# A change to a kernel

A Trainium2 kernel in Tile. Each change is traced through the code before it is run; then its result is given, and at the end why.

## The inputs

From the reference program:

~~~python
D_MODEL = 1024
BATCH = 1
SEQ = 128
DEPTH = 2
DEC_BATCH = 1
DEC_SEQ = 512
PAST_LEN = 128
GRID_W = 64
W_MIX = D_MODEL
W_RET = 3 * D_MODEL // 8
H_RET = 6
DK_RET = W_RET // H_RET
DV_RET = W_RET // H_RET
W_SSD = 3 * D_MODEL // 8
P_SSD = 64
H_SSD = W_SSD // P_SSD
N_SSD = 128
G_SSD = 2
SSD_CONV = 4
CONV_CH = W_SSD + 2 * G_SSD * N_SSD
W_LRU = W_MIX - W_RET - W_SSD
LRU_BLOCKS = 4
LRU_BW = W_LRU // LRU_BLOCKS
LRU_CONV = 4
LRU_C = 8.0
D_FF = ((8 * D_MODEL // 3 + 127) // 128) * 128
FFN_CONV = 3
CHUNK = 64
ROPE_BASE = 10000.0
EPS = 1e-6
IN_DIM = 4 * W_RET + W_SSD + CONV_CH + H_SSD + 2 * W_LRU
kernel_name = "hybrid_ret_ssd_rglru_diffusion_step"
F32 = jnp.float32
~~~

The reference program's inputs, by name, type and shape:

~~~text
x_prompt: float32 [1, 128, 1024]
x_sample: float32 [1, 512, 1024]
c: float32 [1, 1024]
c_ctx: float32 [1024]
state_ret: float32 [1, 2, 2, 6, 64, 64]
state_ssd: float32 [1, 2, 2, 6, 128, 64]
state_lru: float32 [1, 2, 2, 256]
w_ada: float32 [2, 1024, 6144]
b_ada: float32 [2, 6144]
norm1_g: float32 [2, 1024]
norm2_g: float32 [2, 1024]
w_in: float32 [2, 1024, 3334]
ret_decay: float32 [2, 2, 6]
ret_norm_g: float32 [2, 384]
ssd_conv_w: float32 [2, 4, 896]
ssd_conv_b: float32 [2, 896]
ssd_dt_bias: float32 [2, 2, 6]
ssd_a_log: float32 [2, 2, 6]
ssd_d: float32 [2, 6]
ssd_norm_g: float32 [2, 384]
lru_conv_w: float32 [2, 4, 256]
lru_conv_b: float32 [2, 256]
lru_w_a: float32 [2, 2, 4, 64, 64]
lru_b_a: float32 [2, 2, 256]
lru_w_x: float32 [2, 2, 4, 64, 64]
lru_b_x: float32 [2, 2, 256]
lru_lambda: float32 [2, 2, 256]
w_out: float32 [2, 1024, 1024]
ffn_w_up: float32 [2, 1024, 5632]
ffn_conv_w: float32 [2, 3, 5632]
ffn_conv_b: float32 [2, 5632]
ffn_w_down: float32 [2, 2816, 1024]
final_norm_g: float32 [1024]
~~~

## The kernel

This version passes the check below. Parts that the changes do not touch are left out, as marked.

~~~python
import math
from contextlib import ExitStack
import numpy as np
import concourse.bass as bass
import concourse.tile as tile
from concourse import mybir
from concourse._compat import with_exitstack
F32 = mybir.dt.float32
F32R = mybir.dt.float32r
AF = mybir.ActivationFunctionType
ALU = mybir.AluOpType
D = 1024
# ... lines 13 to 24 stand in the diff
def tcol(t):
    return slice(coff(t), coff(t) + 128)
_PSPEC = [
    ("ng", (2, 2, 8)), ("cs", (2, 7, 5)), ("cl", (2, 2, 5)), ("cf", (2, 44, 4)),
# ... lines 29 to 40 left out
class Clock:
    def __init__(self):
        self.t = {k: 0.0 for k in ("PE", "ACT", "DVE", "POOL", "SP", "DMA")}
        self.ready, self.read, self.fin, self.n_pe = {}, {}, 0.0, 0
        self.table, self.cold, self.dep = None, 0.0, 0.0
    def now(self):
        return self.t["PE"]
    def add(self, eng, cost, lat, ins, outs):
        start = max(self.t[eng], self.dep)
        self.dep = 0.0
# ... lines 51 to 67 left out
        fin = start + cost + lat
# ... lines 69 to 74 left out
        self.fin = max(self.fin, fin)
        return fin
    def free(self, n):
        return max([r[0] for r in self.read.get(n, {}).values()] + [self.ready.get(n, (0.0,))[0]])
# ... lines 79 to 86 left out
def tname(x):
    n = getattr(getattr(x, "tensor", x), "name", None)
    return n if n and not n.startswith(SHARED) else None
class Slots:
    def __init__(self, clk, real):
        self.clk, self.real, self.names = clk, real, {}
    def tile(self, shape, dt, tag=None, name=None, bufs=1, **kw):
        if tag is not None:
            kw["tag"] = tag
        t = self.real.tile(shape, dt, name=name, bufs=bufs, **kw)
        if tag is not None:
            L = self.names.setdefault(tag, [])
            L.append(tname(t))
            if len(L) > bufs and L[-1]:
                self.clk.inherit(L[-1], L[-1 - bufs])
        return t
class Engine:
    def __init__(self, clk, real, key):
        self.clk, self.real, self.key = clk, real, key
    def __getattr__(self, fn):
        real = getattr(self.real, fn)
# ... lines 108 to 123 left out
        self.clk.n = n
        c = self.clk
        ns = sum(1 for x in aps[1:] if size(x) == 1 and n > 1)
# ... lines 127 to 132 left out
            tp = kw.get("tile_position")
# ... lines 134 to 170 left out
        c.add(self.key, cost, lat, [x for x in map(tname, ins) if x], [x for x in map(tname, outs) if x])
@with_exitstack
def kernel_body(ctx: ExitStack, tc: tile.TileContext, a: dict, o: dict):
    nc = tc.nc
    clk = Clock()
    PE, ACT, DVE, POOL, SP = (Engine(clk, e, k) for e, k in (
        (nc.tensor, "PE"), (nc.scalar, "ACT"), (nc.vector, "DVE"), (nc.gpsimd, "POOL"), (nc.sync, "SP")))
    const = Slots(clk, ctx.enter_context(tc.tile_pool(name="const", bufs=1)))
    strm = Slots(clk, ctx.enter_context(tc.tile_pool(name="strm", bufs=1)))
    dram = ctx.enter_context(tc.tile_pool(name="dram", bufs=2, space=bass.MemoryType.DRAM))
    ps_mm = ctx.enter_context(tc.tile_pool(name="ps_mm", bufs=2, space=bass.MemoryType.PSUM))
    ps_at = ctx.enter_context(tc.tile_pool(name="ps_at", bufs=4, space=bass.MemoryType.PSUM))
    class Pools:
        def __init__(self):
            self.open = {}
        def enter(self, key, name, side=None):
            cm = tc.tile_pool(name=name, bufs=1, side=side, reuse_waits="tile")
            self.open[key] = (cm, Slots(clk, cm.__enter__()))
        def exit(self, key):
            cm, _ = self.open.pop(key)
            cm.__exit__(None, None, None)
        def __getitem__(self, key):
            return self.open[key][1]
    pl = Pools()
    live = {"mm": 0, "at": 0, "tok": 0}
    freed = {"mm": [], "at": [], "tok": []}
    def get(kind, n=1, keep=0):
        cap, w = {"mm": (2, 1024), "at": (4, 512), "tok": (NTOK, 384)}[kind]
        while live[kind] + n + keep > cap or sum(1 for x in freed[kind] if x > clk.now()) > cap - live[kind] - n:
            yield 1
        live[kind] += n
        for _ in range(max(0, len(freed[kind]) + live[kind] - cap)):
            freed[kind].remove(min(freed[kind]))
        pool = {"mm": ps_mm, "at": ps_at}.get(kind) or pl["tok"].real
        return [pool.tile([128, w], F32, tag=kind, name=kind, bufs=cap) for _ in range(n)]
    def rel(kind, n=1):
        live[kind] -= n
        freed[kind] += [clk.fin] * n
    def small(n, name, bufs=2):
        return const.tile([128, n], F32, tag=name, name=name, bufs=bufs)
    def f(ap):
        return ap.bitcast(F32)
# ... lines 213 to 216 left out
    threads = []
    class Thread:
        def __init__(self, gen, prio):
            self.gen, self.prio, self.wake = gen, prio, clk.now()
    def spawn(gen, prio=1):
        threads.append(Thread(gen, prio))
    def step(t):
# ... lines 224 to 242 stand in the diff
        n_pe = clk.n_pe
        t_begin, stall[0] = clk.now(), 0.0
        while True:
            run_threads()
# ... lines 247 to 253 left out
            if n > 5000:
                def where(g):
                    r = []
                    while g is not None and g.gi_frame is not None:
                        r.append(f"{g.gi_frame.f_code.co_name}:{g.gi_frame.f_lineno} " + str({k: v for k, v in g.gi_frame.f_locals.items() if k in 't d c'.split() and isinstance(v, int)}))
                        g = g.gi_yieldfrom
                    return " > ".join(r)
                print(where(gen), live)
# ... lines 262 to 309 stand in the diff
            if self.n_split <= i:
# ... lines 311 to 319 stand in the diff
    SP.dma_start(craw, a["cT"])
    cst = const.tile([128, 6, 128], F32, name="cst")
    SP.dma_start(cst, a["cst"])
    x = []
    def load_x(key, src):
        pl.enter("xp", key, side="right")
        x[:] = [pl["xp"].tile([128, D], F32, tag=f"x{t}", name="x") for t in range(5)]
        for t in range(5):
            SP.dma_start(x[t], src[t])
# ... lines 329 to 337 stand in the diff
    epsb = const.tile([128, 1], F32, name="epsb")
    DVE.memset(epsb, EPS)
    h_hi = const.tile([128, 8, NT], F32R, name="h_hi")
    h_lo = const.tile([128, 8, NT], F32R, name="h_lo")
    for hh in (h_hi, h_lo):
        DVE.memset(f(hh[:, :, 128:130]), 0.0)
    def P(name, *idx):
        off, shape = _POFF[name]
        n = int(np.prod(shape[len(idx):]))
        k = 0
        for i, d in zip(idx, shape):
            k = k * d + i
        return par[:, off + k * n: off + (k + 1) * n]
# ... lines 351 to 353 left out
        ACT.activation(e, e, AF.Exp, scale=-1.0)
# ... lines 355 to 373 left out
    def setup():
        spi, spo = small(32, "spi", 1), small(32, "spo", 1)
        o_ret, o_al = _POFF["retd"][0], _POFF["alog"][0]
        DVE.tensor_scalar(spi, par[:, o_ret:o_ret + 32], -1.0, None, ALU.mult)
        yield from softplus(spo, spi, 32)
        DVE.tensor_scalar(lg.rearrange("p a b c -> p (a b c)"), spo[:, 0:24], -1.0, None, ALU.mult)
        DVE.tensor_scalar(lam4, spo[:, 24:32], 4.0, None, ALU.mult)
        DVE.tensor_scalar(lam8, spo[:, 24:32], -8.0, None, ALU.mult)
        for l in range(2):
            for d in range(2):
                DVE.tensor_scalar(e1[:, l, :, :, d], lg[:, l, d, :].rearrange("p (j u) -> p u j", u=2), P("idx", d),
                                  None, ALU.mult)
                DVE.tensor_scalar(e2[:, l, :, d], lg[:, l, d, :], P("idx", 2 + d), None, ALU.mult)
        yield
        ACT.activation(negA, par[:, o_al:o_al + 24], AF.Exp)
        ACT.activation(e1, e1, AF.Exp)
        ACT.activation(e2, e2, AF.Exp)
        ACT.activation(g128, lg, AF.Exp, scale=128.0)
        yield
        DVE.tensor_scalar(negA, negA, -1.0, None, ALU.mult)
        DVE.tensor_scalar(e1, e1, 0.125, None, ALU.mult)
    def fm_piece(ps, w, ks, piece):
        hi, lo = w
        c0, c1 = PIECES[piece]
        for k in ks:
            for w_, h_, first, last in ((hi, h_hi, k == 0, False), (hi, h_lo, False, False), (lo, h_hi, False, k == 7)):
                PE.matmul(ps[:, 190 + c0:190 + c1], w_[:, 128 * k:128 * k + 128], h_[:, k, c0:c1], start=first, stop=last)
    def fm_job(then):
        ps, = yield from get("mm")
        w = ws.take()
        for kp in range(4):
# ... lines 405 to 411 left out
    def consume(then, ps):
        rel_ = lambda: rel("mm")
        yield from then(ps[:, 190:832], rel_)
    def fm_primed(thens):
        wps = []
        while mods.get("h", 0) & 7 != 7:
            yield
        for _ in thens:
            ps, = yield from get("mm")
            w = ws.take()
            for ks in (range(0, 4), range(4, 8)):
                fm_piece(ps, w, ks, 0)
                yield
            wps.append((w, ps))
        while mods["h"] != 31:
            yield
        mods["h"] = 0
        for (w, ps), then in zip(wps, thens):
            for ks in (range(0, 4), range(4, 8)):
                fm_piece(ps, w, ks, 1)
                if ks[0]:
                    ws.done()
                    spawn(consume(then, ps), 0)
                yield
    def can(kind, n=1, keep=0):
        cap = {"mm": 2, "at": 4}[kind]
        return live[kind] + n + keep <= cap and sum(1 for x in freed[kind] if x > clk.now()) <= cap - live[kind] - n
    def bank(spare, keep):
        while not spare:
            if can("mm"):
                p, = yield from get("mm")
                left = [2]
# ... lines 444 to 448 left out
            elif can("at", 1, keep):
                p, = yield from get("at")
                spare.append((p, lambda: rel("at")))
# ... lines 452 to 458 stand in the diff
            back()
        n = 0
        while n < len(ks):
            hi, lo = ws.take()
            m = min(2, len(ks) - n)
            for kk in range(m):
# ... lines 465 to 467 left out
                first, last = n + kk == 0, n + kk == len(ks) - 1
                s = slice(kk * ncol, (kk + 1) * ncol)
                for t in range(5):
# ... lines 471 to 478 left out
                    if t == 4 and kk == m - 1:
                        ws.done()
                    if last or t % 2:
                        yield 1
                yield 1
# ... lines 484 to 539 stand in the diff
            g = pl["gn"].tile([128, 1024], F32, tag=f"gate{st}", name="gate")
            SP.dma_start(g, mods["g", l, r][st:st + 1, :].to_broadcast([128, 1024]))
            res.append(g)
        mods["gate", l, r] = res
    def split(hi, lo, src, eng=None):
        ACT.activation(hi, src, AF.Copy)
# ... lines 546 to 552 stand in the diff
        return r
    def norm_front(t, pool):
        xn = pool.tile([128, D], F32, tag="xn", name="xn", bufs=2)
        r = rstd(t, xn)
        if pick(DVE=0.66, ACT=1.04) == "DVE":
            DVE.tensor_scalar(xn, x[t], r, None, ALU.mult)
        else:
            ACT.activation(xn, x[t], AF.Copy, scale=r)
        return xn
    def norm_thread(t, l, which):
        xn = norm_front(t, pl["gn"])
        yield 1
        pp = yield from get("at", 2)
        for k in range(8):
# ... lines 567 to 584 stand in the diff
                ACT.activation(hi, hf[:, sl, :], AF.Copy)
            else:
                DVE.tensor_copy(hi, hf[:, sl, :])
            clk.dep = clk.fin
            eng = pick(DVE=0.6, POOL=1.22)
            (DVE if eng == "DVE" else POOL).tensor_tensor(lo, hf[:, sl, :], f(hi), ALU.subtract)
            yield
# ... lines 592 to 594 left out
        tmp = pl["gn"].tile([128, 512], F32, tag="gt", name="gt", bufs=2)
        DVE.tensor_tensor(tmp[:, :n], ps, g[:, cols], ALU.mult)
        (DVE if pick(DVE=0.6, POOL=1.22) == "DVE" else POOL).tensor_tensor(x[t][:, cols], x[t][:, cols], tmp[:, :n], ALU.add)
    def conv(dst, ps, w, right, rel_):
        nt = right + 2
        ACT.activation(dst, ps, AF.Identity, scale=w[:, 1:2], bias=w[:, nt:nt + 1])
# ... lines 601 to 606 left out
    SEGS = (slice(0, 128), slice(130, NT))
    def lru(l, c, X, Y, done):
        fb = pl["fb"]
# ... lines 610 to 658 left out
            G = pl["fb"].tile([128, NT], F32, tag=tag, name="G")
# ... lines 660 to 681 left out
        ps, = yield from get("at")
# ... lines 683 to 693 left out
        pt, = yield from get("at")
# ... lines 695 to 703 left out
        dr = dram.tile([60, 128], F32, tag="cTd", name="cTd")
# ... lines 705 to 737 left out
        xs = pl["fb"].tile([128, 384], F32, tag=f"xs{t}", name="xs")
# ... lines 739 to 755 left out
        pp = yield from get("at", 2)
# ... lines 757 to 792 left out
        ps, = yield from get("at")
# ... lines 794 to 824 left out
        rel("tok", 2)
        S["y", t] = y
    def ssd_norm(l, S, t):
# ... lines 828 to 834 stand in the diff
        DVE.reciprocal(ss, ss)
        DVE.tensor_scalar(y, y, ss, None, ALU.mult)
        rel("tok")
    def ssd_fin(l, S, t):
        yt, = yield from get("tok")
        ps, = yield from get("at")
# ... lines 841 to 864 left out
        dst, t2 = yield from get("tok", 2)
# ... lines 866 to 945 left out
    def ret_out(l, R, t):
        qT, kT, v, Dm = R["q", t], R["k", t], R["v", t], R["D"]
        T3 = yield from get("tok", 4)
        pp = yield from get("at", 2)
# ... lines 950 to 955 left out
        A = [t_.rearrange("p (j i) -> p j i", j=3) for t_ in A]
# ... lines 957 to 960 left out
        if t > 0:
            while "chain" not in R:
                yield 1
            pp = yield from get("at", 2)
# ... lines 965 to 981 left out
        if t > 0:
            DVE.tensor_tensor(oo, oo, pa[:, 0:384], ALU.add)
        else:
# ... lines 985 to 991 stand in the diff
        yield
        sq = tmp
        ACT.activation(sq, oo, AF.Square)
# ... lines 995 to 997 left out
        ACT.activation(var, var, AF.Sqrt, scale=1.0 / 64.0, bias=epsb)
# ... lines 999 to 1002 left out
        ps, = yield from get("at")
# ... lines 1004 to 1016 left out
    def job(units, gen_fn):
        jobs.append(gen_fn)
        ws.desc.extend(units)
    def hook(fn):
        def g():
            fn()
            if False:
                yield
        job([], g)
    def wait(cond):
        def g():
            while not cond():
# ... lines 1029 to 1050 stand in the diff
        return h_hi
    def hl_():
        return h_lo
    def mixer_jobs(l):
# ... lines 1055 to 1060 stand in the diff
                Y.append(pl["fba"].tile([128, NT], F32, tag=f"Y{c}", name="Y"))
# ... lines 1062 to 1068 stand in the diff
                yield
                spawn(lru_run(c))
            return then
        def lru_run(c):
            while c > len(st["lru"]):
                yield
# ... lines 1075 to 1085 stand in the diff
                yield from conv(cc, ps, P("cs", l, j), 2, rel_)
                yield
                ACT.activation(cc, cc, AF.Silu)
                yield
# ... lines 1090 to 1096 stand in the diff
            ACT.activation(R["v", t], ps[:, 0:384], AF.Copy)
            ACT.activation(S["dtr"][:, t, :], ps[:, 384:390], AF.Copy)
            yield
            st["v"] = st.get("v", 0) + 1
# ... lines 1101 to 1158 left out
        wait(lambda: "done" in S)
# ... lines 1160 to 1167 left out
        wait(lambda: len(st["lru"]) == 2)
        for c in range(2):
            add_fm(a["wfm"][l, 9 + c], lru_gate_then(Y, c, st))
        wait(lambda: st.get("G") == 2)
# ... lines 1172 to 1197 left out
            yield from ret_out(l, R, t)
        def spawn_ret():
            for t in range(5):
                spawn(ret_run(t))
# ... lines 1202 to 1209 stand in the diff
            def o_then(t, ps, hf=hf):
                add_gated(t, l, 1, slice(512 * hf, 512 * hf + 512), ps)
                if False:
                    yield
            add_sweep([a["wout"][l, hf, u] for u in range(3)], (6, 7, 3, 4, 5), 512, hh_, hl_, o_then)
        def part2():
            us = [ws.take() for _ in range(3)]
            for t in range(5):
# ... lines 1218 to 1220 left out
                for hf in range(2):
                    for k in range(3):
                        hi, lo = us[k]
                        s = slice(512 * hf, 512 * hf + 512)
                        PE.matmul(ps[:, s], h_hi[:, k, tcol(t)], hi[:, s], start=(k == 0), stop=False)
                        PE.matmul(ps[:, s], h_hi[:, k, tcol(t)], lo[:, s], start=False, stop=False)
                        PE.matmul(ps[:, s], h_lo[:, k, tcol(t)], hi[:, s], start=False, stop=(k == 2))
                if t == 4:
# ... lines 1229 to 1234 stand in the diff
            rel("tok", 2)
            freed["tok"].clear()
            pl.exit("fba")
            pl.exit("tok")
        hook(end)
    def lru_gate_then(Y, c, st):
        def then(ps, rel_):
# ... lines 1242 to 1245 left out
    def tile_end(t, ps, l, r, which):
        for hf in range(2):
            add_gated(t, l, r, slice(512 * hf, 512 * hf + 512), ps[:, 512 * hf:512 * hf + 512])
        rel("mm")
        yield
        if which == 0:
            SP.dma_start(x_dram[t], x[t])
        if which is not None:
            yield from norm_thread(t, l + (1 if which == 0 else 0), which)
        else:
            y = pl["gn"].tile([128, D], F32, tag="xn", name="yout", bufs=2)
            r = rstd(t, y)
            DVE.scalar_tensor_tensor(y, x[t], r, mods["fg"], ALU.mult, ALU.mult)
# ... lines 1259 to 1264 stand in the diff
                cc = pl["ffn"].tile([128, NT], F32, tag=f"cv{half}", name="cv", bufs=2)
                yield from conv(cc, ps, P("cf", l, 22 * half + j), 1, rel_)
                cur["cv", j, half] = cc
# ... lines 1268 to 1280 left out
        def begin_group(g0, g1):
            def fn():
                tag = "b" if g1 - g0 == 2 else "a"
                cur["act", g0] = [pl["ffn"].tile([128, g1 - g0, NT], F32R, tag=f"{tag}_{nm}", name=nm,
                                                 padded_shape=[128, 2 if tag == "b" else 8, NT]) for nm in ("act_hi", "act_lo")]
            return fn
        def up(g0, g1):
            hook(begin_group(g0, g1))
            j0 = g0
            if g0 == 0:
                job([W(a["wup"][l, 0]), W(a["wup"][l, 22])], lambda: fm_primed([up_then(0, 0, 0), up_then(0, 0, 1)]))
                hook(lambda: load_gate(l, 2))
                j0 = 1
# ... lines 1294 to 1296 left out
        def down(g0, g1):
            for hf in range(2):
                def d_then(t, ps, hf=hf):
                    add_gated(t, l, 2, slice(512 * hf, 512 * hf + 512), ps)
                    if False:
# ... lines 1302 to 1308 stand in the diff
                a_hi, a_lo = cur["act", g0]
                for t in range(5):
                    while ("done", g0 + 1) not in cur:
                        yield 1
                    ps, = yield from get("mm")
                    for hf in range(2):
                        hi, lo = us[hf]
                        s = slice(512 * hf, 512 * hf + 512)
                        for k in range(2):
                            w = slice(512 * k, 512 * k + 512)
                            PE.matmul(ps[:, s], a_hi[:, k, tcol(t)], hi[:, w], start=(k == 0), stop=False)
                            PE.matmul(ps[:, s], a_hi[:, k, tcol(t)], lo[:, w], start=False, stop=False)
                            PE.matmul(ps[:, s], a_lo[:, k, tcol(t)], hi[:, w], start=False, stop=(k == 1))
                    if t == 4:
# ... lines 1323 to 1329 stand in the diff
                up(*GROUPS[-1])
# ... lines 1331 to 1377 stand in the diff
                    SP.dma_start(fg, a["fng"].to_broadcast([128, D]))
                    mods["fg"] = fg
            ffn_jobs(l)
            if l == 1:
                jobs.insert(len(jobs) - 3, None)
        jobs[jobs.index(None)] = None
# ... lines 1384 to 1395 left out
def _layout(inp):
    g = {k: np.asarray(v) for k, v in inp.items()}
    f32 = np.float32
    A = {}
    A["xin"] = np.concatenate([g["x_prompt"][0], g["x_sample"][0]], 0).reshape(5, 128, 1024)
    A["cT"] = np.stack([g["c_ctx"], g["c"][0]], -1).reshape(8, 128, 2).transpose(1, 0, 2)
    A["w_ada"] = g["w_ada"]
    b = g["b_ada"].reshape(2, 3, 4, 1, 512)
# ... lines 1404 to 1409 stand in the diff
    def tmaj(m):
        n = m.shape[-1]
        return m.reshape(2, -1, 2, 128, n).transpose(0, 1, 3, 2, 4).reshape(2, -1, 128, 2 * n)
# ... lines 1413 to 1425 left out
    wl = np.zeros((2, 2, 128, 2, 2, 128), f32)
    for kind, nm in enumerate(("lru_w_a", "lru_w_x")):
# ... lines 1428 to 1434 left out
    ss = g["state_ssd"][0].reshape(2, 2, 2, 3, 128, 64)
# ... lines 1436 to 1442 left out
    def feat(m):
        return np.moveaxis(m.reshape(m.shape[:-1] + (-1, 128)), -1, 0)
# ... lines 1445 to 1466 left out
    tok = np.arange(512)
# ... lines 1468 to 1471 left out
    st = np.stack([-sin, sin], 2).reshape(512, 64)
# ... lines 1473 to 1475 left out
def kernel(**inputs):
# ... lines 1477 to 1479 left out
    A = _layout(inputs)
    arrays, ins, outs = {}, {}, {}
    for name, v in A.items():
        arrays[f"in_{name}"] = v
        ins[name] = nc.dram_tensor(f"in_{name}", v.shape, mybir.dt.from_np(v.dtype), kind="ExternalInput").ap()
    for name, shape in _OUTS.items():
        outs[name] = nc.dram_tensor(f"out_{name}", shape, F32, kind="ExternalOutput").ap()
# ... lines 1487 to 1496 left out
~~~

## The check

Each version is built for the chip and then run in the instruction-level simulator with its race detector on. The run must end, and the outputs must be finite and agree with the reference within bounds. A version can fail by a data race, a semaphore race, a deadlock, NaN or inf, wrong values, a read of memory that it has not written, or a refusal by the build. The simulator fills memory that was never written with NaN and refuses most reads of bytes that still belong to an earlier tile. Tile gives a tile its slot at its first write; tiles of one tag take their slots in the order in which the code first writes them, while other ready work may be reordered; a deadlock over slots is found when the kernel is built.

## Change 1, to the kernel above

~~~diff
--- before.py
+++ after.py
@@ -13,12 +13,14 @@
 NT = 642
 EPS = 1e-6
 GROUPS = ((0, 8), (8, 16), (16, 20), (20, 22))
-NRAW, NSPLIT, LOOK = 4, 3, 2
-NTOK = 34
+NRAW, NSPLIT, LOOK = 2, 3, 2
+NADA, NSTART, CAP = 2, 10, 2
+NTOK = 33
 BACKLOG = 5.0
 SLACK = 1.0
-LOBIAS = 2.0
+LOBIAS = 1.0
 PLAG = 0.0
+PBONUS = 2.0
 PIECES = ((0, 322), (322, 642))
 def coff(t):
     return 0 if t == 0 else 130 + 128 * (t - 1)
@@ -224,19 +226,22 @@
         clk.fin = 0.0
         try:
             pe = next(t.gen)
-            t.wake = (clk.fin or clk.now() + 0.1) - (0 if pe else SLACK)
+            t.wake = clk.fin - (0 if pe else SLACK) if clk.fin else clk.now() + 0.1
         except StopIteration:
             threads.remove(t)
     def run_threads():
         for prio in (0, 1):
-            for t in [t for t in threads if t.prio == prio]:
-                if t.wake > clk.now():
-                    continue
-                if prio and max(clk.t["DVE"], clk.t["ACT"], clk.t["POOL"] - PLAG) > clk.now() + BACKLOG:
-                    continue
+            while True:
+                ready = [t for t in threads if t.prio <= prio and t.wake <= clk.now()]
+                if not ready:
+                    break
+                t = min(ready, key=lambda t: t.wake - PBONUS * (1 - t.prio))
+                if t.prio and max(clk.t["DVE"], clk.t["ACT"], clk.t["POOL"] - PLAG) > clk.now() + BACKLOG:
+                    break
                 step(t)
             if prio == 0:
                 ws.pump()
+                ada.pump()
     stall = [0.0]
     def run(gen):
         n = 0
@@ -262,48 +267,41 @@
                 for t in threads:
                     print("   ", t.prio, round(t.wake - clk.now(), 2), where(t.gen))
                 raise SystemExit
-            if n:
+            if n and not ada.run():
                 clk.t["PE"] += 0.1
                 stall[0] += 0.1
     def pick(**cost):
         return min(cost, key=lambda e: max(clk.t[e], clk.now() - 1.0) + cost[e])
+    def slot_free(tag, bufs):
+        L = strm.names.get(tag, [])
+        return clk.free(L[-bufs]) if len(L) >= bufs else 0.0
     class Stream:
         def __init__(self):
-            self.desc, self.got = [], {}
-            self.n_dma = self.n_split = self.n_take = self.n_done = self.n_free = 0
-        def slot(self, tag, bufs):
-            L = strm.names.get(tag, [])
-            return clk.free(L[-bufs]) if len(L) >= bufs else 0.0
+            self.desc, self.got, self.on = [], {}, False
+            self.n_dma = self.n_split = self.n_take = self.n_done = 0
         def pump(self, force=False):
-            while True:
-                i = self.n_split
-                if i < self.n_dma and sum(1 for d in self.desc[self.n_take:i] if d[2]) < LOOK:
-                    src, n, split = self.desc[i]
-                    if split and self.live() < NSPLIT and (force or self.slot("wh", NSPLIT) <= clk.now() and clk.free(tname(self.got[i])) <= clk.now() + 0.5):
-                        raw = self.got[i]
-                        hi = strm.tile([128, 1024], F32R, tag="wh", name="wh", bufs=NSPLIT)
-                        lo = strm.tile([128, 1024], F32R, tag="wl", name="wl", bufs=NSPLIT)
-                        ACT.activation(hi[:, :n], raw[:, :n], AF.Copy)
-                        eng = DVE if pick(DVE=n / 960 + LOBIAS, POOL=n / 460) == "DVE" else POOL
-                        eng.tensor_tensor(lo[:, :n], raw[:, :n], f(hi[:, :n]), ALU.subtract)
-                        self.got[i] = (hi, lo)
-                        self.n_split += 1
-                        self.n_free += 1
-                        continue
-                    if not split:
-                        self.n_split += 1
-                        continue
+            while self.on:
+                now, i = clk.now(), self.n_split
+                if i < min(self.n_dma, self.n_take + LOOK, self.n_done + NSPLIT) and (
+                        force or slot_free("wh", NSPLIT) <= now and clk.free(tname(self.got[i])) <= now + 0.5):
+                    raw, n = self.got[i], self.desc[i][1]
+                    hi = strm.tile([128, 1024], F32R, tag="wh", name="wh", bufs=NSPLIT)
+                    lo = strm.tile([128, 1024], F32R, tag="wl", name="wl", bufs=NSPLIT)
+                    ACT.activation(hi[:, :n], raw[:, :n], AF.Copy)
+                    eng = DVE if pick(DVE=n / 960 + LOBIAS, POOL=n / 460) == "DVE" else POOL
+                    eng.tensor_tensor(lo[:, :n], raw[:, :n], f(hi[:, :n]), ALU.subtract)
+                    self.got[i] = (hi, lo)
+                    self.n_split += 1
+                    continue
                 i = self.n_dma
-                if i < len(self.desc) and i < self.n_free + NRAW and (force or self.slot("raw", NRAW) <= clk.now() + 0.5):
-                    src, n, split = self.desc[i]
+                if i < min(len(self.desc), self.n_split + NRAW) and (force or slot_free("raw", NRAW) <= now + 0.5):
+                    src, n = self.desc[i]
                     t = strm.tile([128, 1024], F32, tag="raw", name="raw", bufs=NRAW)
                     SP.dma_start(t[:, :n], src)
                     self.got[i] = t
                     self.n_dma += 1
                     continue
                 return
-        def live(self):
-            return sum(1 for i in range(self.n_done, self.n_split) if self.desc[i][2])
         def take(self):
             i = self.n_take
             self.n_take += 1
@@ -311,9 +309,6 @@
                 self.pump(True)
             return self.got.pop(i)
         def done(self, n=1):
-            for i in range(self.n_done, self.n_done + n):
-                if not self.desc[i][2]:
-                    self.n_free += 1
             self.n_done += n
     ws = Stream()
     craw = const.tile([128, 8, 2], F32, name="craw")
@@ -329,9 +324,7 @@
     x_dram = dram.tile([5, 128, D], F32, tag="xd", name="xd", bufs=1)
     load_x("xp_start", a["xin"])
     par = const.tile([128, NPAR], F32, name="par")
-    SP.dma_start(par, a["par"])
     rope = const.tile([128, 4, 2, 64], F32, name="rope")
-    SP.dma_start(rope, a["rope"])
     ident, Lm, Um, P1, P2, ones = (cst[:, i, :] for i in range(6))
     csil = const.tile([128, 8, 32], F32, name="csil")
     DVE.memset(csil, 0.0)
@@ -452,7 +445,7 @@
             else:
                 yield 1
         return spare.pop(0)
-    def sweep_job(ks, ncol, ah, al, then, ready=None, keep=1):
+    def sweep_job(ks, ncol, ah, al, then, ready=None, keep=2):
         outs, spare = [], []
         def finish(t, ps, back):
             yield from then(t, ps)
@@ -484,56 +477,84 @@
             n += m
         if spare:
             spare[0][1]()
-    ada = {}
     mods = {}
-    def ada_job(l, r, k):
-        if k == 0:
-            rows = const.tile([128, 512], F32, tag="rows", name="rows")
-            SP.dma_start(rows, a["bada"][l, r])
+    class Ada:
+        def __init__(self):
+            self.units = [(l, r, k, hf) for l, r in ((0, 1), (0, 2), (1, 0), (1, 1), (1, 2)) for k in range(8)
+                          for hf in range(2)]
+            self.n_dma = self.n_run = 0
+            self.got, self.busy = [], False
+        def pump(self):
+            while (self.n_dma < min(len(self.units), self.n_run + NADA) and self.n_dma < self.limit
+                   and slot_free("araw", NADA) <= clk.now() + 0.5):
+                l, r, k, hf = self.units[self.n_dma]
+                t = strm.tile([128, 1024], F32, tag="araw", name="araw", bufs=NADA)
+                c = 2048 * r + 1024 * hf
+                SP.dma_start(t, a["w_ada"][l, 128 * k:128 * k + 128, c:c + 1024])
+                self.got.append(t)
+                self.n_dma += 1
+        limit = 0
+        def left(self, due):
+            return max(0, 16 * (1 + ((0, 1), (0, 2), (1, 0), (1, 1), (1, 2)).index(due)) - self.n_run)
+        def run(self):
+            if not self.got or clk.ready[tname(self.got[0])][0] > clk.now():
+                return False
+            l, r, k, hf = self.units[self.n_run]
+            if k == 0 and hf == 0:
+                if self.busy or not can("at", 1, 2):
+                    return False
+                self.busy = True
+                self.rows = const.tile([128, 512], F32, tag="rows", name="rows")
+                SP.dma_start(self.rows, a["bada"][l, r])
+                self.ps, = now_(get("at"))
+            raw = self.got.pop(0)
+            for j in (2 * hf, 2 * hf + 1):
+                PE.matmul(self.ps[32 * j:32 * j + 32, :], csil[:, k, :], raw[:, 512 * (j % 2):512 * (j % 2) + 512],
+                          start=(k == 0), stop=(k == 7), tile_position=(0, 32 * j))
+            self.n_run += 1
+            if k == 7 and hf == 1:
+                spawn(self.finish(l, r, self.ps, self.rows))
+            return True
+        def finish(self, l, r, ps, rows):
+            DVE.tensor_tensor(rows, rows, ps, ALU.add)
+            rel("at")
+            yield 1
+            if r > 0:
+                j0 = 0 if r == 1 else 2
+                dr = dram.tile([2, 1024], F32, tag="grow", name="grow", bufs=4)
+                for jj in range(2):
+                    p = 32 * (j0 + jj)
+                    SP.dma_start(dr[:, 512 * jj:512 * jj + 512], rows[p:p + 2, :])
+                mods["g", l, r] = dr
             pt, = yield from get("at")
-            ada[l, r] = (pt, rows)
-        ps, rows = ada[l, r]
-        raws = [ws.take() for _ in range(2)]
-        for j in range(4):
-            PE.matmul(ps[32 * j:32 * j + 32, :], csil[:, k, :], raws[j // 2][:, 512 * (j % 2):512 * (j % 2) + 512],
-                      start=(k == 0), stop=(k == 7), tile_position=(0, 32 * j))
-        ws.done(2)
-        if k == 7:
-            spawn(ada_fin(l, r, ps, rows))
-    def ada_fin(l, r, ps, rows):
-        DVE.tensor_tensor(rows, rows, ps, ALU.add)
-        rel("at")
-        yield 1
-        if r > 0:
-            j0 = 0 if r == 1 else 2
-            dr = dram.tile([2, 1024], F32, tag="grow", name="grow", bufs=4)
-            for jj in range(2):
-                p = 32 * (j0 + jj)
-                SP.dma_start(dr[:, 512 * jj:512 * jj + 512], rows[p:p + 2, :])
-            mods["g", l, r] = dr
-        pt, = yield from get("at")
-        for q in range(4):
-            PE.transpose(pt[:, 128 * q:128 * q + 128], rows[:, 128 * q:128 * q + 128], ident)
-        yield
-        v = pt.rearrange("p (q j s) -> p q j s", q=4, j=4)
-        def cols(j0, name):
-            m = const.tile([128, 8, 2], F32, tag=name, name=name)
-            for jj in range(2):
-                DVE.tensor_copy(m[:, 4 * jj:4 * jj + 4, :], v[:, :, j0 + jj, 0:2])
-            return m
-        def scale(j0, which):
-            s = cols(j0, f"s{which}")
-            DVE.tensor_scalar(s, s, 1.0, None, ALU.add)
-            DVE.tensor_tensor(s, s, P("ng", l, which).unsqueeze(2).to_broadcast([128, 8, 2]), ALU.mult)
-            mods["s", l, which] = s
-        if r == 0:
-            mods["sh", l, 0] = cols(0, "sh0")
-            scale(2, 0)
-        elif r == 1:
-            mods["sh", l, 1] = cols(2, "sh1")
-        else:
-            scale(0, 1)
-        rel("at")
+            for q in range(4):
+                PE.transpose(pt[:, 128 * q:128 * q + 128], rows[:, 128 * q:128 * q + 128], ident)
+            yield
+            v = pt.rearrange("p (q j s) -> p q j s", q=4, j=4)
+            which = 0 if r == 0 else 1
+            if r < 2:
+                sh = mods["sh", l, which] = const.tile([128, 8, 2], F32, tag=f"sh{which}", name="sh")
+                for jj in range(2):
+                    DVE.tensor_copy(sh[:, 4 * jj:4 * jj + 4, :], v[:, :, 2 * r + jj, 0:2])
+            if r != 1:
+                s = const.tile([128, 8, 2], F32, tag=f"s{which}", name="s")
+                for jj in range(2):
+                    DVE.tensor_scalar(s[:, 4 * jj:4 * jj + 4, :], v[:, :, (2 if r == 0 else 0) + jj, 0:2], 1.0, None, ALU.add)
+                DVE.tensor_tensor(s, s, P("ng", l, which).unsqueeze(2).to_broadcast([128, 8, 2]), ALU.mult)
+                mods["s", l, which] = s
+            rel("at")
+            self.busy = False
+    ada = Ada()
+    def now_(gen):
+        try:
+            next(gen)
+        except StopIteration as e:
+            return e.value
+        raise AssertionError
+    def need(due):
+        while ada.left(due) or ada.busy:
+            if ada.left(due) == 0 or not ada.run():
+                yield 1
     def load_gate(l, r):
         res = []
         for st in range(2):
@@ -546,7 +567,7 @@
         clk.dep = clk.fin
         (eng or DVE).tensor_tensor(lo, src, f(hi), ALU.subtract)
     def rstd(t, junk):
-        ss, r = small(1, "ss", 4), small(1, "rs", 4)
+        ss, r = small(1, "ss", 6), small(1, "rs", 6)
         ACT.activation(junk, x[t], AF.Square, accum_out=ss)
         ACT.activation(ss, ss, AF.Sqrt, scale=1.0 / D, bias=epsb)
         DVE.reciprocal(r, ss)
@@ -567,18 +588,17 @@
             PE.transpose(pp[k // 4][:, 128 * (k % 4):128 * (k % 4) + 128], xn[:, 128 * k:128 * k + 128], ident)
         yield
         hf = pl["gn"].tile([128, 8, 128], F32, tag="hf", name="hf", bufs=2)
-        yield from modulate(hf, lambda k: pp[k // 4][:, 128 * (k % 4):128 * (k % 4) + 128], t, l, which, True)
+        yield from modulate(hf, lambda k: pp[k // 4][:, 128 * (k % 4):128 * (k % 4) + 128], t, l, which)
         mods["h"] = mods.get("h", 0) | 1 << t
-    def modulate(hf, src, t, l, which, psum):
+    def modulate(hf, src, t, l, which):
         s, sh, st = mods["s", l, which], mods["sh", l, which], 0 if t == 0 else 1
         for e in range(2):
             for k in range(4 * e, 4 * e + 4):
-                if pick(DVE=0.32 if psum else 0.26, ACT=0.35) == "ACT":
+                if pick(DVE=0.32, ACT=0.35) == "ACT":
                     ACT.activation(hf[:, k, :], src(k), AF.Identity, scale=s[:, k, st:st + 1], bias=sh[:, k, st:st + 1])
                 else:
                     DVE.tensor_scalar(hf[:, k, :], src(k), s[:, k, st:st + 1], sh[:, k, st:st + 1], ALU.mult, ALU.add)
-            if psum:
-                rel("at")
+            rel("at")
             sl = slice(4 * e, 4 * e + 4)
             hi, lo = h_hi[:, sl, tcol(t)], h_lo[:, sl, tcol(t)]
             if pick(ACT=0.52, DVE=0.34) == "ACT":
@@ -828,7 +848,7 @@
         y, z = S["y", t], S["z", t]
         DVE.tensor_tensor(y, y, z, ALU.mult)
         yield
-        ss = small(1, "yss", 2)
+        ss = small(1, "yss", 6)
         ACT.activation(z, y, AF.Square, accum_out=ss)
         ACT.activation(ss, ss, AF.Sqrt, scale=1.0 / 384.0, bias=epsb)
         yield
@@ -985,7 +1005,7 @@
             DVE.tensor_copy(oo, pa[:, 0:384])
         rel("at")
         rel("tok", 5)
-        mu, var = small(6, "mu", 2), small(6, "var", 2)
+        mu, var = small(6, "mu", 6), small(6, "var", 6)
         DVE.tensor_reduce(mu, o3, mybir.AxisListType.X, ALU.add)
         DVE.tensor_scalar(mu, mu, 1.0 / 64.0, None, ALU.mult)
         DVE.tensor_tensor(o3, o3, per_head(mu, 6), ALU.subtract)
@@ -1029,22 +1049,29 @@
                 yield
         job([], g)
     def W(src):
-        return (src, 1024, True)
-    def ada_units(l, r, k):
-        return [(a["w_ada"][l, 128 * k:128 * k + 128, 2048 * r + 1024 * hf:2048 * r + 1024 * hf + 1024], 1024, False)
-                for hf in range(2)]
-    def add_ada(l, r, k):
-        job(ada_units(l, r, k), lambda: ada_job(l, r, k))
-    backlog = []
+        return (src, 1024)
+    phase = {"n": 0, "due": None}
     def bg():
-        if backlog:
-            add_ada(*backlog.pop(0))
+        if phase["due"] is None:
+            return
+        phase["n"] += 1
+        p, i = phase, phase["n"]
+        def g():
+            while ada.left(p["due"]) > CAP * (p["n"] - i) and ada.run():
+                if False:
+                    yield
+        job([], g)
+    def begin_phase(due):
+        nonlocal phase
+        phase = {"n": 0, "due": due}
+        if due is not None:
+            hook(lambda: setattr(ada, "limit", ada.n_run + ada.left(due)))
     def add_fm(src, then):
         job([W(src)], lambda: fm_job(then))
         bg()
     def add_sweep(srcs, ks, ncol, ah, al, then, **kw):
         ns = [ncol * min(2, len(ks) - 2 * i) for i in range(len(srcs))]
-        job([(s[:, :n], n, True) for s, n in zip(srcs, ns)],
+        job([(s[:, :n], n) for s, n in zip(srcs, ns)],
             lambda: sweep_job(ks, ncol, ah(), al(), then, **kw))
         bg()
     def hh_():
@@ -1055,6 +1082,10 @@
         S, R, X, Y, Gs = {}, {}, [], [], []
         st = {}
         def begin():
+            if l == 0:
+                pl.exit("st")
+                pl.exit("xp")
+                mods["started"] = 8
             pl.enter("tok", f"tok{l}")
             pl.enter("fba", f"fba{l}")
             for c in range(2):
@@ -1062,7 +1093,8 @@
                 X.append(pl["fba"].tile([128, NT], F32, tag=f"A{c}", name="X"))
             R["v"] = None
             S["dtr"] = small(30, "dtr", 1).rearrange("p (t h) -> p t h", t=5)
-        hook(begin)
+        if l:
+            hook(begin)
         def xl_then(c):
             def then(ps, rel_):
                 yield from conv(X[c], ps, P("cl", l, c), 2, rel_)
@@ -1075,11 +1107,13 @@
             yield from lru(l, c, X[c], Y[c], st["lru"])
         def xbc_then(n, j):
             def then(ps, rel_):
-                if "fb" not in pl.open:
-                    while mods["h"] != 0:
+                while "fb" not in pl.open:
+                    if mods["h"] != 0 or l == 0 and mods.get("started") != 8:
                         yield
-                    pl.exit("gn")
-                    pl.exit("xp")
+                        continue
+                    for key in ("st", "gn", "xp"):
+                        if key in pl.open:
+                            pl.exit(key)
                     pl.enter("fb", f"fb{l}")
                 C[n] = pl["fb"].tile([128, NT], F32, tag=f"C{n}", name="C")
                 cc = C[n]
@@ -1090,7 +1124,11 @@
                 st["C"] = st.get("C", 0) + 1
             return then
         C = [None] * 7
-        job([W(a["wfm"][l, 3]), W(a["wfm"][l, 4])], lambda: fm_primed([xbc_then(0, 3), xbc_then(1, 4)]))
+        first = fm_primed if l else start
+        job([W(a["wfm"][l, 3]), W(a["wfm"][l, 4])], lambda: first([xbc_then(0, 3), xbc_then(1, 4)]))
+        if l == 0:
+            hook(begin)
+        begin_phase((l, 2))
         st["lru"] = []
         def v_then(t, ps):
             R["v", t], = yield from get("tok")
@@ -1202,8 +1240,8 @@
         for j in range(3):
             add_fm(a["wfm"][l, 11 + j], g_then(j))
         hook(spawn_ret)
-        while backlog:
-            bg()
+        begin_phase(None)
+        job([], lambda: need((l, 1)))
         hook(lambda: load_gate(l, 1))
         wait(lambda: "fin" in S)
         for hf in range(2):
@@ -1229,6 +1267,7 @@
                     ws.done(3)
                 spawn(tile_end(t, ps, l, 1, 1))
                 yield
+        job([], lambda: need((l, 2)))
         job([W(a["wout2"][l, k]) for k in range(3)], part2)
         def end():
             assert live["tok"] == 2, live
@@ -1259,6 +1298,8 @@
             SP.dma_start(o["y"][t], y)
     def ffn_jobs(l):
         hook(lambda: pl.enter("ffn", f"ffn{l}"))
+        if l == 0:
+            begin_phase((1, 0))
         cur = {}
         def up_then(j, g0, half):
             def then(ps, rel_):
@@ -1302,7 +1343,7 @@
                         yield
                 add_sweep([a["wdn"][l, hf, u] for u in range(g0 // 2, g1 // 2)], range(g1 - g0), 512,
                           lambda: cur["act", g0][0], lambda: cur["act", g0][1], d_then,
-                          ready=lambda k: ("done", g0 + k) in cur)
+                          ready=lambda k: ("done", g0 + k) in cur, keep=1)
         def down_last(g0):
             def last():
                 us = [ws.take() for _ in range(2)]
@@ -1323,7 +1364,10 @@
                         ws.done(2)
                     spawn(tile_end(t, ps, l, 2, 0 if l == 0 else None))
                     yield
+            if l == 0:
+                job([], lambda: need((1, 0)))
             job([W(a["wdn"][l, hf, g0 // 2]) for hf in range(2)], last)
+            begin_phase(None)
         for g in GROUPS[:-1]:
             up(*g)
             if g == GROUPS[-2]:
@@ -1331,47 +1375,114 @@
             down(*g)
         down_last(GROUPS[-1][0])
         hook(lambda: pl.exit("ffn"))
-    with tc.manual_schedule():
-        ACT.activation(csil[:, :, 0:2], craw, AF.Silu)
-        pl.enter("gn", "gn_start", side="right")
-        pl.enter("st", "st")
-        xT = []
-        def start_norm(t):
-            xn = norm_front(t, pl["st"])
+    def start(thens):
+        st = pl["st"]
+        xT = st.tile([128, 8, NT], F32, name="xT")
+        DVE.memset(xT[:, :, 128:130], 0.0)
+        rows = st.tile([128, 512], F32, name="rows0")
+        SP.dma_start(rows, a["bada0"])
+        raws = []
+        def load():
+            if len(raws) < 16:
+                raws.append(st.tile([128, 1024], F32, tag="ar", name="ar", bufs=NSTART))
+                SP.dma_start(raws[-1], a["wada0"][(len(raws) - 1) // 4, (len(raws) - 1) % 4])
+        for _ in range(4):
+            load()
+        SP.dma_start(par, a["par"])
+        ws.on = True
+        ws.pump()
+        for _ in range(NSTART - 4):
+            load()
+        mods["h"] = 0
+        s, sh = (const.tile([128, 8, 2], F32, tag=nm, name=nm) for nm in ("s0", "sh0"))
+        flags = {"x": 0, "k": 0}
+        def norm(t):
+            xn = norm_front(t, st)
             yield 1
             pp = yield from get("at", 2)
             for k in range(8):
                 PE.transpose(pp[k // 4][:, 128 * (k % 4):128 * (k % 4) + 128], xn[:, 128 * k:128 * k + 128], ident)
             yield
-            hf = pl["st"].tile([128, 8, 128], F32, tag=f"hf{t}", name="hf")
             for e in range(2):
-                (DVE.tensor_copy if e else ACT.copy)(hf[:, 4 * e:4 * e + 4, :].rearrange("p k i -> p (k i)"), pp[e])
-            rel("at", 2)
-            xT.append(hf)
-        def start_all():
-            for t in range(5):
-                yield from start_norm(t)
-            yield from setup()
-        def start():
-            spawn(start_all())
-            for k in range(8):
-                yield from ada_job(0, 0, k)
-                yield
-            while ("s", 0, 0) not in mods or len(xT) < 5:
-                yield
-            for t in range(5):
-                spawn(start_mod(t))
-        def start_mod(t):
-            yield from modulate(xT[t], lambda k: xT[t][:, k, :], t, 0, 0, False)
-            mods["h"] = mods.get("h", 0) | 1 << t
-        job([u for k in range(8) for u in ada_units(0, 0, k)], start)
-        hook(lambda: pl.exit("st"))
+                dst, src = xT[:, 4 * e:4 * e + 4, tcol(t)], pp[e].rearrange("p (k i) -> p k i", k=4)
+                if pick(ACT=0.48, DVE=0.6) == "ACT":
+                    ACT.activation(dst, src, AF.Copy)
+                else:
+                    DVE.tensor_copy(dst, src)
+                rel("at")
+            flags["x"] += 1
+            if flags["x"] == 5:
+                SP.dma_start(rope, a["rope"])
+        def part(q, ps):
+            r = rows[:, 128 * q:128 * q + 128]
+            DVE.tensor_tensor(r, r, ps[:, 128 * q:128 * q + 128], ALU.add)
+            yield 1
+            pt, = yield from get("at")
+            PE.transpose(pt[:, 0:128], r, ident)
+            yield
+            v = pt[:, 0:128].rearrange("p (j s) -> p j s", j=4)
+            ks = slice(2 * q, 2 * q + 2)
+            DVE.tensor_copy(sh[:, ks, :], v[:, 0:2, 0:2])
+            DVE.tensor_scalar(s[:, ks, :], v[:, 2:4, 0:2], 1.0, None, ALU.add)
+            DVE.tensor_tensor(s[:, ks, :], s[:, ks, :], P("ng", 0, 0)[:, ks].unsqueeze(2).to_broadcast([128, 2, 2]), ALU.mult)
+            rel("at")
+            for k in (2 * q, 2 * q + 1):
+                spawn(feat(k), 0)
+        def feat(k):
+            while flags["x"] < 5:
+                yield
+            if True:
+                for st_, seg in enumerate(SEGS):
+                    h, sc, b = xT[:, k, seg], s[:, k, st_:st_ + 1], sh[:, k, st_:st_ + 1]
+                    if pick(DVE=0.46, ACT=0.7) == "DVE":
+                        DVE.tensor_scalar(h, h, sc, b, ALU.mult, ALU.add)
+                    else:
+                        ACT.activation(h, h, AF.Identity, scale=sc, bias=b)
+                if pick(ACT=0.63, DVE=0.4) == "ACT":
+                    ACT.activation(h_hi[:, k, :], xT[:, k, :], AF.Copy)
+                else:
+                    DVE.tensor_copy(h_hi[:, k, :], xT[:, k, :])
+                clk.dep = clk.fin
+                eng = DVE if pick(DVE=0.74, POOL=1.5) == "DVE" else POOL
+                eng.tensor_tensor(h_lo[:, k, :], xT[:, k, :], f(h_hi[:, k, :]), ALU.subtract)
+                yield 1
+                flags["k"] += 1
+        for t in range(5):
+            spawn(norm(t), 0)
+        ps, = yield from get("at")
+        wps, u, k = [], 0, 0
+        while k < 8:
+            if u < 16 and clk.ready[tname(raws[u])][0] <= clk.now():
+                q, kp = u // 4, u % 4
+                for kk in range(2):
+                    for j in range(4):
+                        PE.matmul(ps[32 * j:32 * j + 32, 128 * q:128 * q + 128], csil[:, 2 * kp + kk, :],
+                                  raws[u][:, 512 * kk + 128 * j:512 * kk + 128 * j + 128], start=(kp == 0 and kk == 0),
+                                  stop=(kp == 3 and kk == 1), tile_position=(0, 32 * j))
+                u += 1
+                load()
+                if kp == 3:
+                    spawn(part(q, ps), 0)
+            elif flags["k"] > k:
+                if k == 0:
+                    for _ in thens:
+                        p, = yield from get("mm")
+                        wps.append((ws.take(), p))
+                for w, p in wps:
+                    for piece in range(2):
+                        fm_piece(p, w, (k,), piece)
+                k += 1
+            yield 1
+        ws.done(2)
+        rel("at")
+        for (w, p), then in zip(wps, thens):
+            spawn(consume(then, p), 0)
+        spawn(setup())
+    with tc.manual_schedule():
+        ACT.activation(csil[:, :, 0:2], craw, AF.Silu)
+        pl.enter("st", "st", side="right")
         for l in range(2):
-            if l == 0:
-                backlog = [(0, 1, k) for k in range(8)] + [(0, 2, k) for k in range(8)]
             mixer_jobs(l)
-            if l == 0:
-                backlog = [(1, r, k) for r in range(3) for k in range(8)]
             if l == 1:
                 def fin_load():
                     fg = pl["gn"].tile([128, D], F32, tag="hf", name="fg", bufs=2)
@@ -1404,6 +1515,10 @@
     ba = np.zeros((2, 3, 4, 32, 512), f32)
     ba[:, :, :, 0:2, :] = b
     A["bada"] = ba.reshape(2, 3, 128, 512)
+    A["wada0"] = g["w_ada"][0, :, 0:2048].reshape(4, 2, 128, 2, 4, 256).transpose(4, 0, 2, 1, 3, 5).reshape(4, 4, 128, 1024)
+    b0 = np.zeros((2, 2, 32, 4, 128), f32)
+    b0[:, :, 0:2] = g["b_ada"][0, 0:2048].reshape(2, 4, 2, 128).transpose(0, 2, 1, 3)[:, :, None]
+    A["bada0"] = b0.reshape(128, 512)
     w = g["w_in"]
     def fmaj(m):
         return m.reshape(2, 8, 128, -1, 128).transpose(0, 3, 2, 1, 4).reshape(2, -1, 128, 1024)
~~~

### Trace

1. The hunks in order.
   - Constants: NRAW 2, NADA 2, NSTART 10, CAP 2, NTOK 33, LOBIAS 1, PBONUS 2.
   - `run_threads`: picks the ready thread of least wake, and the backlog test applies only to prio 1.
   - `run`: an idle turn calls `ada.run()`.
   - `Stream`: the unsplit units go, and `on` gates the pump.
   - `par` and `rope` DMAs move into `start`.
   - `sweep_job`: keep=2.
   - `Ada`: own ring `araw`, one PSUM `at` tile, tags `rows`, `s*`, `sh*`.
   - Small tags `ss`, `rs`, `yss`, `mu`, `var`: 6 bufs.
   - `modulate`: PSUM form only.
   - Phases, `need`, and `begin` after `start` for layer 0.
   - `xbc_then`: new pool exits.
   - `start`: pool `st` with `xT`, `rows0`, `ar` and `xn`, and five norm threads.
   - Host arrays `wada0`, `bada0`.

2. Does the host layout match? `reshape(4, 2, 128, 2, 4, 256)` splits rows into (kp, kk, p) and columns into (h, q, c). After the transpose the free index is 512kk+256h+c. Block j reads 512kk+128j, so h=j//2 and the feature block is 2q+j%2. `sh` takes v[:,0:2] and `s` takes v[:,2:4] for ks=2q..2q+1. `bada0` puts (h, jj, s) on partition 64h+32jj+s, which is 32j+s. For q=3, k is 6 and 7. Consistent.

3. PSUM flags in `start`. Column tile j starts its group at kp=0, kk=0. Starting q=1 clears the written bits of q=0 in that bank and quadrant, but q=0 is complete and only bits are cleared, as the Trainium skill's PSUM page says. `fm_piece` writes 190..512 and 512..832, two banks, with start at k=0 in each. Closed.

4. Are the halo columns written? `DVE.memset(xT[:, :, 128:130], 0.0)` runs first. The norms fill tcol(0)=0..128 up to tcol(4)=514..642. `feat` waits for `flags["x"] < 5` to fail, scales the two SEGS in place, then copies all 642 columns. No NaN comes from there. `par` is issued before `part` uses P("ng"), and `rope` when flags["x"]==5.

5. Stream by hand. For `take` of i, n_take becomes i+1, so i < n_take+2. `part2` holds three: the third has i = n_done+2 < n_done+3. The load bound n_split+2 matches raw's two slots. In `start`, two are taken and `done(2)` follows. No stuck loop appears.

6. Ada. The limit is 32 for (0,2). `need((0,1))` may find busy set by (0,2); then it only yields, and the idle `ada.run()` must progress the group. The counter lines for n are left out, but a yield without PE work presumably leads there. `busy` clears in `finish`. Tags s1/sh1 are rewritten only after the layer 1 limit is set. For r=0, 1, 2 the indices 2r+jj and 2+jj or jj equal the old ones. Closed on the printed lines.

7. Pools. On the right are xp_start, then st; `begin` exits st then xp, last in first out. `st` holds 20544+8192+40960+2048 bytes, with x 20480: 92224. The streams take 10*4096 = 40960, h_hi and h_lo 41088; what remains visible is small. This stays well under 208 KiB.

8. Five norm threads. `for t in range(5): spawn(norm(t), 0)` gives all five the same wake, clk.now(). At the next `run_threads`, step(norm 0) runs `norm_front`, and its wake becomes clk.fin, which lies beyond now because it awaits ACT and DVE work. The loop then picks norm 1, 2, 3, 4, since PE time does not move and prio 0 skips the backlog break. Hence all five fronts are written before any transpose.

9. What do the fronts need? Each begins `xn = pool.tile(..., tag="xn", ..., bufs=2)` and its first write is `ACT.activation(junk, x[t], AF.Square, ...)`. The third xn needs the first released, that is, norm 0's eight transposes (T0). The fourth needs T1 and the fifth needs T2. T0 and T1 are on PE and need only their own fronts, so a forward wait alone is not yet a cycle.

10. Follow T2. Its outputs are two `at` tiles. There are four slots, and T0 and T1 have taken four (pp0, pp1), or three plus `ps` with T1 itself then short by one. T2 therefore needs the evacuation copies of pp0: `ACT.activation(dst, src, AF.Copy)` or `DVE.tensor_copy(dst, src)`. These are written after the fifth front. On ACT the copy stands behind Square 4, which waits for T2's release of xn. On DVE it stands behind `DVE.reciprocal(r, ss)` of front 4, which needs Square 4. Cycle: Square 4 → T2 → copy of pp0 → Square 4. If `ps` is written before T1, the same cycle closes one round earlier through Square 3.

11. Does another choice escape? `pick` chooses only ACT or DVE for the copy, and both are blocked. The Trainium skill's PSUM page says ScalarE and VectorE queues are strict FIFO, so nothing passes the blocked Square on the chip. The body runs under `tc.manual_schedule()`, so the written order is presumably the queue order. A reordering of the copies ahead of the fronts would dissolve it. The old code ran `yield from start_norm(t)` one after another, so transposes and copies of t came before the front of t+1. The new 6 bufs for `ss` and `rs` do not affect xn.

12. Remaining places. `setup` is spawned after `start` at prio 1 with an early wake; its readers belong to later jobs, partly unseen. NTOK 33 rests on counts left out. keep=2 lets a sweep take an `at` tile with one other live, which suffices for five halves.

13. Weighing. No wrong value or race was found in layout, flags or pools. The fault that comes first is the slot cycle of xn and at in the start phase, met on every schedule that keeps the written order. The forecast is a deadlock reported at build; the doubt is whether the builder reorders the copies.

Verdict before the run: it deadlocks (chance of passing: 41 in 100).

### Result

The version deadlocked.

~~~text
DeadlockException: Deadlock detected!
Tile xn_163 (needed by I-166, InstActivation from kernel.py::111) is waiting for a slot of tag 'xn' (without tag= or offset=, a tile's tag is its name) of pool 'st' (bufs=2); all of that tag's slots are held by xn_149, xn_156.
Tile at_200 (needed by I-205, InstMatmult from kernel.py::111) is waiting for a slot of tag 'at' (without tag= or offset=, a tile's tag is its name) of pool 'ps_at' (bufs=4); all of that tag's slots are held by at_141, at_177, at_178, at_199.
Tile ar_219 (needed by I-220, InstDMACopy from kernel.py::111) is waiting for a slot of tag 'ar' (without tag= or offset=, a tile's tag is its name) of pool 'st' (bufs=10); all of that tag's slots are held by ar_116, ar_118, ar_120, ar_127, ar_129, ar_131, ar_133, ar_135, ar_137, ar_197.
If the tiles on a line above must be live at the same time, raise bufs= for their tag or give some of them another tag.
  line 1602, in kernel: with tile.TileContext(nc) as tc:
~~~

## Trying a fix

Steps 9 and 10 found this, in step 10's earlier form: `at_141` is `ps`. `xn_163` is the fourth front and needs `xn_149`, read by the second transposes. Those need `at_200`, blocked until `at_177` or `at_178` is copied behind I-166. `ar_219` trails the stopped PE queue.

~~~diff
--- before.py
+++ after.py
@@ -573,6 +573,6 @@
         DVE.reciprocal(r, ss)
         return r
-    def norm_front(t, pool):
-        xn = pool.tile([128, D], F32, tag="xn", name="xn", bufs=2)
+    def norm_front(t, pool, bufs=2):
+        xn = pool.tile([128, D], F32, tag="xn", name="xn", bufs=bufs)
         r = rstd(t, xn)
         if pick(DVE=0.66, ACT=1.04) == "DVE":
@@ -1398,5 +1398,5 @@
         flags = {"x": 0, "k": 0}
         def norm(t):
-            xn = norm_front(t, st)
+            xn = norm_front(t, st, 5)
             yield 1
             pp = yield from get("at", 2)
~~~

With five `xn` slots no front waits for a transpose, so the `at` copies behind the Squares can run. Pool `st` grows by 12288 bytes; with x it holds 104512, below the 110784 that `ffn`, `gn` and x visibly hold together in the FFN phase, so space likely suffices. The main risk is a second fault hidden behind this one, for instance in later `tile_end` norms, which keep two slots under the new thread order. Chance of passing: 68 in 100.

The patched version passed the check.

The run confirms that five `xn` slots in `start` cure the fault and that the larger `st` fits. The patched version was not run on a chip. The five spawned norms stay, nothing is serialised, and the price is 12288 bytes in `st`. The run does not prove the forecast's space comparison, which left other pools out. The later norms passed with two slots, so no printed line shows another place to mend.

## Why change 1 failed

The deciding rule is that tiles of one tag get slots in written order (the check's text), that while all of the tag's slots are held one must be released first, and that under `tc.manual_schedule()` each engine keeps its written order, so nothing passes the waiting write on its engine. The wait never ends if, for every slot of the tag, the release, or work that it depends on, stands behind the waiting write in an engine's order. A release written later on an engine that can still advance does come: the third front got the slot of the first, although the first transposes are written after it. The passing kernel before the change also had two `xn` slots, but `start_all` ran `yield from start_norm(t)` one at a time, so each tile's transposes and copies were written before the next front.

On a chip. The build stops while the instructions are being ordered, so no program exists and nothing reaches a chip.

The trace in hindsight. The forecast was right. Steps 8 and 10 decided it: fronts written ahead, and copies written behind a blocked Square. Step 9 is false in "T0 and T1 are on PE and need only their own fronts": T1 also needs two `at` slots, and only one was left. Step 10's main path, "T0 and T1 have taken four (pp0, pp1)" and Square 4, is not what happened; its closing alternative is. Step 1 is inexact in "picks the ready thread of least wake": the key also takes `PBONUS` off the wake of prio 0 threads, which changes nothing among the five norms. The result settles step 11's doubt, since no reordering dissolved the cycle. Step 6 (idle turns), step 11 (queue order) and step 12 (`setup` readers, NTOK) leaned on left-out lines or a guess; the patched version passed with those parts unchanged.

To carry over. When a serial chain of generators becomes several spawned threads, count how many instances write their first tile of a tag before the first release is written, and compare that with `bufs`. A count above `bufs` is not yet a deadlock: follow each awaited release, and see whether anything it needs is queued behind the blocked write. Include PSUM tiles the parent already holds, because a release may depend on copies queued there.
